# A change to a kernel

A Trainium2 kernel in Tile. Each change is traced through the code before it is run; then its result is given, and at the end why.

## The inputs

From the reference program:

~~~python
D_MODEL = 1024
BATCH = 1
SEQ = 256
DEPTH = 2
GRID_W = 64
CTX_LEN = 256
D_FF = 2816
CONV_WIDTH = 31
CONV_PAD = (CONV_WIDTH - 1) // 2
N_Q_HEADS = 16
N_KV_HEADS = 4
HEAD_DIM = 64
WINDOW = 128
BLOCK = 128
ROPE_BASE = 10000.0
NORM_EPS = 1e-6
N_MOD = 9
N_CONV_LAYERS = (DEPTH + 1) // 2
N_ATTN_LAYERS = DEPTH // 2
Q_DIM = N_Q_HEADS * HEAD_DIM
KV_DIM = N_KV_HEADS * HEAD_DIM
kernel_name = "hybrid_conv_swa_macaron_prefix_trunk"
_drawn_inputs = setup_inputs
def setup_inputs(seed: int = 0) -> dict:
    key = jax.random.key(seed)
    ks = jax.random.split(key, 32)
    f32 = jnp.float32
    def nrm(k, shape, s):
        return jax.random.normal(k, shape, f32) * s
    D, F = D_MODEL, D_FF
    NC, NA = N_CONV_LAYERS, N_ATTN_LAYERS
    return {
        "x": nrm(ks[0], (BATCH, SEQ, D), 1.0),
        "c": nrm(ks[1], (BATCH, D), 1.0),
        "ctx": nrm(ks[2], (BATCH, CTX_LEN, D), 1.0),
        "c_ctx": nrm(ks[3], (D,), 1.0),
        "norm_g": 1.0 + nrm(ks[4], (DEPTH, 3, D), 0.05),
        "ada_w": nrm(ks[5], (DEPTH, D, N_MOD * D), D ** -0.5),
        "ada_b": nrm(ks[6], (DEPTH, N_MOD * D), 0.02),
        "ffn1_wi": nrm(ks[7], (DEPTH, D, 2 * F), D ** -0.5),
        "ffn1_wo": nrm(ks[8], (DEPTH, F, D), F ** -0.5),
        "ffn2_wi": nrm(ks[9], (DEPTH, D, 2 * F), D ** -0.5),
        "ffn2_wo": nrm(ks[10], (DEPTH, F, D), F ** -0.5),
        "conv_pw1_w": nrm(ks[11], (NC, D, 2 * D), D ** -0.5),
        "conv_pw1_b": nrm(ks[12], (NC, 2 * D), 0.02),
        "conv_dw_w": nrm(ks[13], (NC, CONV_WIDTH, D), CONV_WIDTH ** -0.5),
        "conv_dw_b": nrm(ks[14], (NC, D), 0.02),
        "conv_ln_g": 1.0 + nrm(ks[15], (NC, D), 0.05),
        "conv_ln_b": nrm(ks[16], (NC, D), 0.02),
        "conv_pw2_w": nrm(ks[17], (NC, D, D), D ** -0.5),
        "conv_pw2_b": nrm(ks[18], (NC, D), 0.02),
        "attn_w_qkv": nrm(ks[19], (NA, D, Q_DIM + 2 * KV_DIM), D ** -0.5),
        "attn_w_o": nrm(ks[20], (NA, Q_DIM, D), Q_DIM ** -0.5),
        "attn_sink": nrm(ks[21], (NA, N_Q_HEADS), 1.0),
        "final_g": 1.0 + nrm(ks[22], (D,), 0.05),
    }
def setup_inputs(seed=0):
    import zlib
    import numpy as np
    out = dict(_drawn_inputs(seed))
    spreads = {}
    factors = {'conv_pw1_b': 8.0,
     'conv_dw_b': 5.915,
     'conv_ln_g': 2.692,
     'conv_ln_b': 7.995,
     'conv_pw2_b': 4.608,
     'attn_sink': 24.715}
    for name, (base, spread) in spreads.items():
        noise = np.random.default_rng([zlib.crc32(name.encode()), seed]).standard_normal(out[name].shape)
        drawn = base * np.exp(spread * noise) if base else spread * noise
        out[name] = __import__('jax').numpy.asarray(drawn.astype(out[name].dtype))
    for name, factor in factors.items():
        out[name] = (out[name] * factor).astype(out[name].dtype)
    return out
~~~

## The kernel

This version passes the check below. Parts that the changes do not touch are left out, as marked.

~~~python
from contextlib import ExitStack
from itertools import chain
import numpy as np
import concourse.bass as bass
import concourse.tile as tile
from concourse import mybir
from concourse.masks import make_identity
from concourse._compat import with_exitstack
F32 = mybir.dt.float32
F32R = mybir.dt.float32r
BF16 = mybir.dt.bfloat16
AF = mybir.ActivationFunctionType
ALU = mybir.AluOpType
P = 128
D = 1024
CT = D // P
T = 256
NFF = 22
GROUPS = ((0, 8), (8, 15), (15, 22))
CW = 31
UW = T + CW - 1
EPS = 1e-6
# ... lines 23 to 40 stand in the diff
        "x505 A4 X3 x606 N3 E5 C2 x604 D0 O0 A5 X4 x606 N4 e6 C3 L0 A6 X5 x702 N5 E6 C4 h0 x703 D1 O1 A7 X6 x702 N6 "
        "C5 L0 x703 A8 X7 x703 N7 C6 h0 x703 D2 O2 A9 X8 W00 N8 e7 C7 A10 X9 W01 N9 E7 C8 W02 D3 O3 A11 X10 W10 N10 "
        "C9 L0 W11 A12 X11 W03 N11 C10 h0 W12 D4 O4 A13 X12 W04 N12 C11 f0 W13 A14 X13 W14 N13 C12 W20 D5 O5 A15 X14 "
# ... lines 44 to 50 stand in the diff
QP = range(6)
SEQ = ("c1 g00 g10 c1 g20 c2 g01 g11 g21 c1 w12 x00 y00 w1 x01 y01 w5 x10 q0 x11 y10 w2 y11 d0 q1 a0 w1 r0 d1 b0 "
       "s00 r1 V00 s10 V10 h0 u00 R0 R1 u10 w8 n00 a1 o00 n01 s20 b1 o01 V20 h1 n02 u20 m10 a2 o02 m11 b2 h2 s01 "
       "Z01 c1 m12 a3 m20 b3 h3 s11 z11 c2 f4 m21 m22 s21 z21 a4 m30 b4 h4 m31 m32 a5 m40 b5 h5 m41 m42 a6 m50 b6 "
       "h6 L4 m51 m52 a7 m60 b7 h7 m61 m62 m70 m71 m72")
NQ = 34
# ... lines 57 to 70 stand in the diff
CTX = slice(T, 2 * T)
SL = (LAT, CTX)
O_ADAB = 0
O_NG = O_ADAB + 144
O_PW1B = O_NG + 48
O_DWW = O_PW1B + 16
O_DWB = O_DWW + CT * CW
O_LNG = O_DWB + 8
O_LNB = O_LNG + 8
O_PW2B = O_LNB + 8
O_FG = O_PW2B + 8
O_CC = O_FG + 8
O_DWBP = O_CC + 16
N_PAR = O_DWBP + len(PC) * PH
@with_exitstack
def trunk(ctx, tc, a, out):
    nc = tc.nc
    const = ctx.enter_context(tc.tile_pool(name="const", bufs=1))
    rawp = ctx.enter_context(tc.tile_pool(name="rawp", bufs=2))
    hip = ctx.enter_context(tc.tile_pool(name="hip", bufs=4))
    lop = ctx.enter_context(tc.tile_pool(name="lop", bufs=4))
    adap = ctx.enter_context(tc.tile_pool(name="adap", bufs=3))
    work = ctx.enter_context(tc.tile_pool(name="work", bufs=2))
    small = ctx.enter_context(tc.tile_pool(name="small", bufs=2))
    hp = ctx.enter_context(tc.tile_pool(name="hp", bufs=1))
    mp = ctx.enter_context(tc.tile_pool(name="mp", bufs=1))
    ps = ctx.enter_context(tc.tile_pool(name="ps", bufs=5, space=bass.MemoryType.PSUM))
    pv = ctx.enter_context(tc.tile_pool(name="pv", bufs=1, space=bass.MemoryType.PSUM))
    pn = ctx.enter_context(tc.tile_pool(name="pn", bufs=2, space=bass.MemoryType.PSUM))
    par = const.tile([P, N_PAR], F32, name="par")
# ... lines 101 to 104 left out
    srow = const.tile([P, 2, D], F32, name="srow")
    junk = const.tile([P, D], BF16, name="junk")
# ... lines 107 to 116 left out
    nc.sync.dma_start(out=par, in_=a["par"])
    make_identity(nc, ident)
    nc.vector.memset(ones, 1.0)
    nc.vector.memset(k1024, 1.0 / D)
# ... lines 121 to 123 left out
    def pcol(off, i):
        return par[:, off + i:off + i + 1]
# ... lines 126 to 130 left out
    def fetch(n):
        while len(raws) < min(n, len(stream)):
# ... lines 133 to 135 left out
            raws.append(raw)
    def load_half(q):
        i = len(got) if q == 0 else len(got) - 1
        ap, sz, eng = stream[i]
        if q == 0:
            fetch(i + 1)
            got.append((hip.tile([P, 2048], F32R, tag="hi", name="hi"), lop.tile([P, 2048], F32R, tag="lo", name="lo")))
        raw, (hi, lo) = raws[i], got[i]
        h = sz // 2
        nc.scalar.activation(out=hi[:, q * h:(q + 1) * h], in_=raw[:, q * h:(q + 1) * h], func=AF.Copy)
        m = h if eng is nc.vector else h // 2
        for z in range(q * h, (q + 1) * h, m):
            eng.tensor_tensor(out=lo[:, z:z + m], in0=raw[:, z:z + m], in1=hi.bitcast(F32)[:, z:z + m], op=ALU.subtract)
        if q:
            raws[i] = None
            fetch(i + 2)
    def load(n):
        while len(got) < min(n, len(stream)):
# ... lines 154 to 158 left out
            hi = hip.tile([P, 2048], F32R, tag="hi", name="hi")
            lo = lop.tile([P, 2048], F32R, tag="lo", name="lo")
            hf = hi.bitcast(F32)
            h = sz // (4 if i >= len(stream) - NQ else 2)
            m = h if eng is nc.vector else sz // 4
            for q in range(0, sz, h):
                w = h
                nc.scalar.activation(out=hi[:, q:q + w], in_=raw[:, q:q + w], func=AF.Copy)
                for z in range(q, q + w, m):
                    e = min(z + m, q + w)
                    eng.tensor_tensor(out=lo[:, z:e], in0=raw[:, z:e], in1=hf[:, z:e], op=ALU.subtract)
            got.append((hi, lo))
# ... lines 171 to 174 left out
        load(i + 1 + ahead)
        b = got[i]
        got[i] = None
        return b
    def add(aps, pool=()):
        for k, (ap, sz) in enumerate(aps):
            stream.append((ap, sz, nc.gpsimd if k in pool else nc.vector))
    def add_ffn(l, w, pool):
        aps = []
        for gi, (lo_, hi_) in enumerate(GROUPS):
            aps += [(a[f"wi{w}_{l}"][j], 2048) for j in range(lo_, hi_)]
            aps += [(a[f"wo{w}_{l}_{gi}"][cp], 2 * (hi_ - lo_) * P) for cp in range(4)]
        add(aps, pool)
# ... lines 188 to 194 stand in the diff
    add([(a["qkv"][i], 2048) for i in range(6)], QP)
    add([(a["wo"][i], 2048) for i in range(4)], range(3))
    add_ffn(1, 2, EDGE[2:])
    def mm3(o, wh, wl, xh, xl, first, last):
        nc.tensor.matmul(o, wh, xh, start=first, stop=False)
        nc.tensor.matmul(o, wh, xl, start=False, stop=False)
        return nc.tensor.matmul(o, wl, xh, start=False, stop=last)
    def split(src, hi, lo, hif):
        i_ = nc.scalar.activation(out=hi, in_=src, func=AF.Copy)
        return i_, nc.vector.tensor_tensor(out=lo, in0=src, in1=hif, op=ALU.subtract)
    todo = [(0, t) for t in range(16, 72)] + [(1, t) for t in range(72)]
    LATONLY = set((1, t) for t in range(40, 72))
    done = [0]
    def ada(n):
        for _ in range(n):
# ... lines 210 to 213 left out
            wt = adap.tile([P, D], F32, tag="adaw", name="adaw")
            nc.sync.dma_start(out=wt, in_=a[f"adaT{l}"][t])
            for s in range(1 if (l, t) in LATONLY else 2):
                nc.vector.tensor_tensor_reduce(
                    out=junk, in0=wt, in1=srow[:, s, :], scale=1.0, scalar=pcol(O_ADAB, 72 * l + t),
                    op0=ALU.mult, op1=ALU.add, accum_out=cols[l][:, t, s:s + 1])
# ... lines 220 to 224 left out
    def accum(s, c, tail=False):
        if c == 0:
            nc.scalar.activation(out=acc[s], in_=X[:, c, SL[s]], func=AF.Square)
        else:
            sq = work.tile([P, T], F32, tag="sq", name="sq")
# ... lines 230 to 232 left out
            nc.vector.tensor_tensor(out=acc[s], in0=acc[s], in1=sq, op=ALU.add)
    def bcast(cl, dst):
        dg = small.tile([P, 2, P], F32, tag="dg", name="dg")
        for b in range(2):
            nc.vector.tensor_scalar(out=dg[:, b], in0=ident, scalar1=cl[:, b:b + 1], scalar2=None, op0=ALU.mult)
        return nc.tensor.matmul(dst[:, 0:2 * P], ones, dg.rearrange("p b k -> p (b k)"), start=True, stop=True)
    powed = [None]
    def rstd_root(s, sq=None):
        parts = [acc[s]] if sq is None else [acc[s], sq]
# ... lines 242 to 246 left out
    def root_of(pc):
        v = small.tile([P, 2], F32, tag="v", name="v")
        nc.vector.tensor_scalar(out=v, in0=pc[:, 0:2], scalar1=EPS, scalar2=None, op0=ALU.add)
# ... lines 250 to 252 left out
    def rstd(s, sq=None, r=None):
        r = rstd_root(s, sq) if r is None else r
        R = pn.tile([P, 512], F32, tag="pn", name="pn")
        bcast(r, R)
        return R
    coef = {}
    def coefs(l, i):
        if (l, i) not in coef:
            ada_until(l, 24 * i + 16)
            A = small.tile([P, CT, 2], F32, tag="A", name="A")
            ns = 1 if (l, i) == (1, 2) else 2
            for s in range(ns):
                nc.vector.scalar_tensor_tensor(
                    out=A[:, :, s], in0=cols[l][:, 24 * i + 8:24 * i + 16, s], scalar=1.0,
                    in1=par[:, O_NG + 24 * l + 8 * i:O_NG + 24 * l + 8 * i + 8], op0=ALU.add, op1=ALU.mult)
            coef[l, i] = A
        return coef[l, i]
    def norm(s, l, i, r=None):
        coefs(l, i)
        with tc.high_priority(offset=HP):
            R = rstd(s) if r is None else r
            for c in range(CT):
                modulate(s, c, l, i, R[:, :T])
    def modulate_a(s, c, l, i, R, two=0):
# ... lines 277 to 298 left out
    XG = []
    def ffn(l, i, streams, pre_ctx, mid, per_block, begun=None, later=None):
# ... lines 301 to 316 left out
        def glu(blk, kk, sl, inter):
            hi, lo = blk
# ... lines 319 to 334 left out
        def glu_end(g, u, kk, sl):
            n = sl.stop - sl.start
            sg = work.tile([P, 512], F32, tag="sg", name="sg")
            nc.scalar.activation(out=sg[:, :n], in_=g[:, :n], func=AF.Silu)
            mt = work.tile([P, 512], F32, tag="mt", name="mt")
            nc.vector.tensor_tensor(out=mt[:, :n], in0=sg[:, :n], in1=u[:, :n], op=ALU.mult)
            order[0] = split(mt[:, :n], MH[:, kk, sl], ML[:, kk, sl], MHf[:, kk, sl])[1]
        def outp(blk, n, cp, sl, gate, last):
            nonlocal fin
            hi, lo = blk
            w_ = sl.stop - sl.start
            for cc in range(2):
                c = 2 * cp + cc
                o_ = ps.tile([P, 512], F32, tag="ps", name="o")
# ... lines 349 to 351 left out
                for s in streams:
                    if SL[s].start >= sl.start and SL[s].stop <= sl.stop:
                        order[0] = residual(s, c, o_[:, SL[s].start - sl.start:SL[s].stop - sl.start], gate[:, c, s:s + 1])
                        if last:
                            fin = accum(s, c, len(streams) == 1)
                            if len(streams) == 1:
                                if c % 4 == 0:
                                    XG.append(adap.tile([P, 4, T], F32, tag="adaw", name="XG"))
# ... lines 360 to 408 left out
    R0 = work.tile([P, 2, T], F32, tag="mt", name="R0")
    sel = const.tile([P, 2], F32, name="sel")
    A0 = small.tile([P, CT, 2], F32, tag="A", name="A")
    coef[0, 0] = A0
    b1 = const.tile([P, CT], F32, name="b1")
# ... lines 414 to 417 left out
        for _ in range(n):
            nc.tensor.matmul(gu[2][1][:, 0:P], ones, ident, start=True, stop=True)
    def load_chunk():
        j = len(chunks)
        if j in (0, 2, 6):
            big.append(mp.tile([P, 2, CT, 256], F32, tag=("mh", "ml", None, "mh")[j // 2], name="ch"))
# ... lines 424 to 444 left out
        asb = work.tile([P, 512], F32, tag="sg", name="asb")
# ... lines 446 to 464 left out
    def first_mm(c, k, z=(0, 3)):
        hi, lo = hb[k]
# ... lines 467 to 472 left out
    with tc.manual_schedule(engines=MS):
# ... lines 474 to 477 left out
        for q in (2, 3):
            nc.vector.tensor_tensor(out=sel, in0=sel, in1=ident[:, 32 * q:32 * q + 2], op=ALU.add)
# ... lines 480 to 483 left out
        xx = [(hip, lop)[s].tile([P, CT, T], F32, tag=("hi", "lo")[s], name="xx") for s in range(2)]
        rs = [const.tile([P, 2], F32, name=f"r{s}") for s in range(2)]
        def squares(v):
# ... lines 487 to 490 left out
            nc.vector.tensor_tensor(out=z[:, c + 2:c + 4], in0=xs[:, 2:], in1=xs[:, 2:], op=ALU.mult)
            nc.vector.tensor_tensor(out=z[:, c:c + 2], in0=z[:, c:c + 2], in1=z[:, c + 2:c + 4], op=ALU.add)
# ... lines 493 to 501 left out
        def root(s):
            r = rs[s]
            nc.vector.tensor_reduce(out=r, in_=pc[:, 4 * s:4 * s + 4].rearrange("p (b h) -> p b h", h=2),
                                    axis=mybir.AxisListType.X, op=ALU.add)
            nc.gpsimd.tensor_tensor(out=r, in0=r, in1=nhalf[:, 0:2], op=ALU.pow)
        dgs = []
        def diag(s):
            dgs.append(small.tile([P, 2, P], F32, tag="dg", name="dg"))
            nc.vector.tensor_tensor(out=dgs[s], in0=ident[:, None, :].to_broadcast([P, 2, P]),
                                    in1=rs[s][:, :, None].to_broadcast([P, 2, P]), op=ALU.mult)
        def spread(s):
            nc.tensor.matmul(gu[2][0][:, SL[s]], ones, dgs[s].rearrange("p b k -> p (b k)"), start=True, stop=True)
        def keep(s):
            nc.scalar.activation(out=R0[:, s], in_=gu[2][0][:, SL[s]], func=AF.Copy)
        def fetch0(v):
            i, z = v // 10, v % 10
            if z == 0:
                if i == 2:
                    raws.append([adap.tile([P, 2, 512], F32, tag="adaw", name="rawz") for _ in range(2)])
                else:
                    t = rawp.tile([P, 2048], F32, tag="raw", name="raw")
                    raws.append([by_kt(t)[:, q] for q in range(2)])
            nc.sync.dma_start(out=raws[i][z], in_=by_kt(stream[i][0])[:, z])
        def split0(k, v):
            i, z = v // 10, v % 10
            if z == 0 and k == "s":
                got.append((hip.tile([P, 2048], F32R, tag="hi", name="hi"), lop.tile([P, 2048], F32R, tag="lo", name="lo")))
                hb.append(got[i])
                used[0] += 1
            hi, lo = (by_kt(t)[:, z] for t in hb[i])
            hf = by_kt(hb[i][0].bitcast(F32))[:, z]
            raw = raws[i][z]
            if k == "s":
                nc.scalar.activation(out=hi, in_=raw, func=AF.Copy)
                return
            for q in (0, 1) if k in "zZ" else ((0,) if k in "uU" else (1,)):
                eng = nc.vector if k in "zuv" else nc.gpsimd
                eng.tensor_tensor(out=lo[:, q], in0=raw[:, q], in1=hf[:, q], op=ALU.subtract)
            if z == 1:
                got[i] = None
        ops = {"x": squares, "y": sums, "q": root, "d": diag, "r": spread, "R": keep, "s": lambda v: split0("s", v), **{k: (lambda v, k=k: split0(k, v)) for k in "zuvZUV"}, "w": warm, "a": cols_a, "b": cols_b, "h": modulate2,
               "m": lambda v: first_mm(v // 10, v % 10), "f": fetch, "g": fetch0,
               "n": lambda v: first_mm(v // 10, v % 10, (0, 2)), "o": lambda v: first_mm(v // 10, v % 10, (2, 3)), "c": lambda v: [load_chunk() for _ in range(v)],
               "L": load}
        for t in SEQ.split():
            ops[t[0]](int(t[1:]))
        pc = xx = None
        nc.sync.dma_start(out=srow[:, 0, :], in_=a["c"].broadcast_to([P, D]))
        nc.sync.dma_start(out=srow[:, 1, :], in_=a["cctx"].broadcast_to([P, D]))
        nc.sync.dma_start(out=sink, in_=a["sink"].broadcast_to([P, 16]))
        nc.scalar.activation(out=srow, in_=srow, func=AF.Silu)
        nc.vector.tensor_scalar(out=sink8, in0=sink, scalar1=8.0, scalar2=None, op0=ALU.mult)
    chunks = big = hb = None
    ffn(0, 0, (0, 1), pre_ctx=None, mid=lambda: norm(0, 0, 1), per_block=lambda: ada(2 + (done[0] < 6)), begun=gu)
    Dt = mp.tile([P, CT, 2 * T], F32, tag="mh", name="Dt")
    U = mp.tile([P, CT, max(2 * UW, 2 * PH * UQ)], F32, tag="ml", name="U")
# ... lines 558 to 565 stand in the diff
        for kt in kts:
            for blk, u, g in cs:
                hi, lo = blk
# ... lines 569 to 588 stand in the diff
                q = slice(SL[s].start - sl.start, SL[s].stop - sl.start)
                nc.vector.scalar_tensor_tensor(out=UV[:, c, s, 15:15 + T], in0=u[:, q], scalar=pcol(O_PW1B, c), in1=sg[:, q],
                                               op0=ALU.add, op1=ALU.mult)
    def wk(c, k):
        return pcol(O_DWW, c * CW + k)
    def dview(c, a_, b_):
        return Dt[:, c, a_ * T:b_ * T].rearrange("p (s t) -> p s t", t=T)
    lag = []
    def stats(c, a_, b_):
        q = slice(a_ * T, b_ * T)
        d = Dt[:, c, q]
        if c == 0:
            nc.vector.tensor_copy(out=S1, in_=d)
            nc.scalar.activation(out=accj, in_=d, func=AF.Square)
            return
        nc.vector.tensor_tensor(out=S1[:, q], in0=S1[:, q], in1=d, op=ALU.add)
        sq = work.tile([P, 512], F32, tag="sg", name="sqj")
        nc.scalar.activation(out=sq[:, q], in_=d, func=AF.Square)
        lag.append([LAG, lambda: nc.vector.tensor_tensor(out=accj[:, q], in0=accj[:, q], in1=sq[:, q], op=ALU.add)])
# ... lines 608 to 613 left out
    def taps_v(c, a_, b_, ks=0):
        At = pv.tile([P, 512], F32, tag="pv", name="A").rearrange("p (s t) -> p s t", t=T)
        def src(k, z=slice(a_, b_)):
            return UV[:, c, z, k:k + T]
        def taps(k0, k1, z=slice(a_, b_)):
            for k in range(k0, k1):
                d = At[:, z]
                if k == 0:
                    nc.vector.tensor_scalar(out=d, in0=src(k, z), scalar1=wk(c, k), scalar2=None, op0=ALU.mult)
                else:
                    nc.vector.scalar_tensor_tensor(out=d, in0=src(k, z), scalar=wk(c, k), in1=d, op0=ALU.mult, op1=ALU.add)
                yield
        if ks:
            for s in range(2):
                yield from taps(0, ks, slice(s, s + 1))
        yield from taps(ks, CW)
        d, e = dview(c, a_, b_), At[:, a_:b_]
        ended.add(c)
        if c == 0:
            nc.vector.tensor_scalar(out=d, in0=e, scalar1=pcol(O_DWB, c), scalar2=None, op0=ALU.add)
            return
        nc.vector.scalar_tensor_tensor(out=d, in0=e, scalar=pcol(O_DWB, c), in1=K0[:, a_ * T:b_ * T].rearrange("p (s t) -> p s t", t=T),
                                       op0=ALU.add, op1=ALU.subtract)
        yield
        stats(c, a_, b_)
    def taps_p(c, a_, b_):
        def some(a_, b_, k0, k1):
            n = b_ - a_
            A_ = dview(c, a_, b_)
            if k0 == 1:
                nc.scalar.activation(out=A_, in_=UV[:, c, a_:b_, 0:T], func=AF.Identity, scale=wk(c, 0), bias=pcol(O_DWB, c))
            for k in range(k0, k1, 2):
                pr = adap.tile([P, 2, 2, T], F32, tag="adaw", name="pr")
                for q in range(2):
                    nc.scalar.activation(out=pr[:, q, :n], in_=UV[:, c, a_:b_, k + q:k + q + T], func=AF.Copy, scale=wk(c, k + q))
                for q in range(2):
                    nc.gpsimd.tensor_tensor(out=A_, in0=A_, in1=pr[:, q, :n], op=ALU.add)
                yield
        if KP:
            for s in range(a_, b_):
                yield from some(s, s + 1, 1, 1 + 2 * KP)
        yield from some(a_, b_, 1 + 2 * KP, CW)
        q = slice(a_ * T, b_ * T)
        nc.gpsimd.tensor_tensor(out=Dt[:, c, q], in0=Dt[:, c, q], in1=K0[:, q], op=ALU.subtract)
    class Queue:
        def __init__(self):
            self.gens = []
        def pump(self, n):
            while n > 0 and self.gens:
                try:
                    next(self.gens[0])
                    n -= 1
                    if self is qv:
                        step()
# ... lines 668 to 719 stand in the diff
        for z, o in ((S1[:, SL[s]], 0), (acc[s], 2)):
            for b in range(2):
                nc.tensor.matmul(pc[:, o + b:o + b + 1], z[:, b * P:(b + 1) * P], k1024, start=True, stop=True)
        return pc
    def ln_root(pc):
        m = small.tile([P, 2], F32, tag="mr", name="m")
        nc.vector.tensor_copy(out=m, in_=pc[:, 0:2])
        v = small.tile([P, 2], F32, tag="v", name="v")
        nc.vector.tensor_tensor(out=v, in0=m, in1=m, op=ALU.mult)
        nc.vector.scalar_tensor_tensor(out=v, in0=pc[:, 2:4], scalar=EPS, in1=v, op0=ALU.add, op1=ALU.subtract)
        r = small.tile([P, 2], F32, tag="r", name="r")
        nc.gpsimd.tensor_tensor(out=r, in0=v, in1=nhalf[:, 0:2], op=ALU.pow)
        return m, r
    def ln_scale(s, c, R):
        t2 = work.tile([P, T], F32, tag="t2", name="t2")
        nc.vector.tensor_tensor(out=t2, in0=Dt[:, c, SL[s]], in1=R[:, T:], op=ALU.subtract)
        nc.vector.tensor_tensor(out=t2, in0=t2, in1=R[:, :T], op=ALU.mult)
        y = work.tile([P, T], F32, tag="sq", name="sq")
        nc.scalar.activation(out=y, in_=t2, func=AF.Silu, scale=pcol(O_LNG, c), bias=pcol(O_LNB, c))
        nc.scalar.activation(out=HH[:, c, SL[s]], in_=y, func=AF.Copy)
        return y
    def ln_low(s, c, y):
        nc.vector.tensor_tensor(out=HL[:, c, SL[s]], in0=y, in1=HHf[:, c, SL[s]], op=ALU.subtract)
    def ln(s):
        with tc.high_priority(offset=HP):
            m, r = ln_root(ln_stat(s))
            R = pn.tile([P, 512], F32, tag="pn", name="pn")
            bcast(m, R[:, T:])
            bcast(r, R)
            for c in range(CT):
                ln_low(s, c, ln_scale(s, c, R))
    def proj(blk, cp, s, gate, bias):
        hi, lo = blk
        for cc in range(2):
            c = 2 * cp + cc
            o_ = ps.tile([P, 512], F32, tag="ps", name="o")
            for kt in range(CT):
                o = (cc * 8 + kt) * P
                mm3(o_[:, :T], hi[:, o:o + P], lo[:, o:o + P], HH[:, kt, SL[s]], HL[:, kt, SL[s]], kt == 0, kt == 7)
            if bias is None:
                residual(s, c, o_[:, :T], gate[:, c, s:s + 1])
            else:
                y = work.tile([P, 512], F32, tag="mt", name="y")[:, :T]
                nc.scalar.activation(out=y, in_=o_[:, :T], func=AF.Identity, bias=pcol(bias, c), scale=1.0)
# ... lines 764 to 770 stand in the diff
        return [ps.tile([P, 512], F32, tag="ps", name="ug") for _ in range(2)]
    def take():
        i = used[0]
        used[0] += 1
        b = got[i]
        got[i] = None
        return b
    load(used[0] + 2)
    with tc.manual_schedule(engines=MS):
        st = {}
        both = slice(0, 2 * T)
        def put(k, *v):
            st[k] = v[0] if len(v) == 1 else v
        def begin(c, sl):
            st["g", c] = [take() if sl != CTX else st.pop(("w", c)), *new_ug()]
# ... lines 786 to 792 left out
        def ctx_(c):
            begin(c, CTX)
            pw1_mm([st["g", c]], range(8), CTX)
        def full(c):
            begin(c, both)
            pw1_mm([st["g", c]], range(8), both)
        def end(c, sl):
            _, u, g = st.pop(("g", c))
            pw1_end(u, g, c, sl)
        def spot():
            R = st["R"] = pn.tile([P, 512], F32, tag="pn", name="pn")
            bcast(st.pop("r"), R)
# ... lines 805 to 807 left out
        def shift():
            while 0 not in ended:
                qv.pump(1)
            pk = pn.tile([P, 512], F32, tag="pn", name="pn")
            nc.tensor.matmul(pk, ones, Dt[:, 0, :], start=True, stop=True)
            nc.scalar.activation(out=K0, in_=pk, func=AF.Copy, scale=1.0 / P)
        def first_stats():
            nc.vector.tensor_tensor(out=Dt[:, 0, :], in0=Dt[:, 0, :], in1=K0, op=ALU.subtract)
            stats(0, 0, 2)
        def tap(c, n):
            gen = st.setdefault(("t", c), taps_t(c))
            for _ in range(n):
                next(gen, None)
        def closed():
            qv.pump(99)
            step(9)
        def root():
            st["m"], st["r"] = ln_root(st.pop("pc"))
            st["R"] = pn.tile([P, 512], F32, tag="pn", name="pn")
        ops = {
            "A": lat, "r": lambda _: put("r", rstd_root(1)), "B": lambda _: spot(),
# ... lines 829 to 837 stand in the diff
            "o": lambda c: ln_low(0, c, st.pop(("n", c)))}
        for t in SEQ2.split():
# ... lines 840 to 846 stand in the diff
    pb = [block(ahead=3 - k) for k in range(4)]
    for cp in range(4):
        proj(pb[cp], cp, 0, g2, O_PW2B)
    norm(0, 0, 2)
    for cp in range(4):
        proj(pb[cp], cp, 1, g2, O_PW2B)
    pb = None
    left = {}
    ffn(0, 2, (0, 1), pre_ctx=lambda: norm(1, 0, 2), mid=lambda: norm(0, 1, 0),
        per_block=lambda: ada(1 + (done[0] < 56)))
    ffn(1, 0, (0, 1), pre_ctx=lambda: norm(1, 1, 0), mid=None, per_block=lambda: ada(2), later=left)
    rest = {}
    def left_mm(c):
        o_ = rest[c] = ps.tile([P, 512], F32, tag="ps", name="o")
        (hi, lo), n = left["b"][c // 2 - 2], left["n"]
        for kk in range(n):
            o = (c % 2 * n + kk) * P
            mm3(o_[:, :T], hi[:, o:o + P], lo[:, o:o + P], left["H"][:, kk, CTX], left["L"][:, kk, CTX], kk == 0, kk == n - 1)
            yield
    def left_square(c):
        residual(1, c, rest.pop(c)[:, :T], left["g"][:, c, 1:2])
        rest["sq", c] = work.tile([P, T], F32, tag="sq", name="sq")
# ... lines 869 to 878 left out
    cs = work.tile([P, 512], F32, tag="sg", name="cs")
# ... lines 880 to 884 left out
    g2 = cols[1][:, 40:48, :]
# ... lines 886 to 888 left out
    def qkv_bank(k):
        QH, QL = qk
        QHf = QH.bitcast(F32)
        if k in (1, 3):
            z = slice(0, T) if k == 1 else slice(T, 512)
# ... lines 894 to 897 left out
    def keep_room():
        left.clear()
        qk.extend(mp.tile([P, 3072], F32R, tag=g, name="Q" + g[1].upper()) for g in ("mh", "ml"))
    def qkv_mm(k):
        if k not in (3, 5):
            blk = take()
# ... lines 904 to 907 left out
        hi, lo = blk
        bank = banks[k] = (ps if k < 3 else pn).tile([P, 512], F32, tag="ps" if k < 3 else "pn", name="o")
        sl = SL[1] if k in (3, 5) else SL[0]
        for q, kt in [(q, kt) for kt in range(CT) for q in range(2)] if k == 0 else [(q, kt) for q in range(2) for kt in range(CT)]:
                d = bank[:, q * T:(q + 1) * T]
                if k == 0:
                    o = (q * 8 + kt) * P
                    mm3(d, hi[:, o:o + P], lo[:, o:o + P], HH[:, kt, sl], HL[:, kt, sl], kt + q == 0, kt + q == CT)
                elif k in (4, 5):
                    tk = slice(sl.start + q * P, sl.start + (q + 1) * P)
                    o = kt * T
                    mm3(d, HH[:, kt, tk], HL[:, kt, tk], hi[:, o:o + T], lo[:, o:o + T], kt == 0, kt == 7)
                else:
                    o = (q * 8 + kt) * P
                    mm3(d, hi[:, o:o + P], lo[:, o:o + P], HH[:, kt, sl], HL[:, kt, sl], kt == 0, kt == 7)
                yield
    banks, gens = {}, {}
    def pump(v):
# ... lines 926 to 928 left out
        for _ in range(n):
# ... lines 930 to 947 left out
    for _ in range(3):
        z = adap.tile([P, 2, 520], F32, tag="adaw", name="S")
        homes.append([z[:, h, :513] for h in range(2)])
    homes.append([work.tile([P, 528], F32, tag="mt", name="S")[:, :513] for _ in range(2)])
# ... lines 952 to 987 left out
            PT[t % 2] = (hip, lop)[t % 2].tile([P, 4, 512], F32, tag=("hi", "lo")[t % 2], name="PT")
# ... lines 989 to 998 left out
    ov = pv.tile([P, 2, T], F32, tag="pv", name="ov")
# ... lines 1000 to 1011 left out
        (hi, lo), o_ = acc_wo[3]
# ... lines 1013 to 1018 left out
        (hi, lo), o_ = acc_wo[cp]
# ... lines 1020 to 1023 left out
    def out_end(c):
        o_ = acc_wo[c // 2][1] if c % 2 == 0 else acc_wo.pop(c // 2)[1]
        residual(0, c, o_[:, c % 2 * T:(c % 2 + 1) * T], g2[:, c, 0:1])
        if c < 4:
            if c == 2:
                st["sg"] = work.tile([P, 512], F32, tag="sg", name="sq")
# ... lines 1030 to 1034 left out
    def out_sum(c):
        if c == 0:
            sqs.append(pn.tile([P, 512], F32, tag="pn", name="pn"))
        for b in range(2):
            nc.tensor.matmul(sqs[-1][:, b:b + 1], sqs[c][:, b * P:(b + 1) * P], k1024, start=c + b == 0, stop=c + b == CT)
    def out_spread():
        st["R"] = pn.tile([P, 512], F32, tag="pn", name="pn")
        bcast(st["root"], st["R"])
    def busy(n):
        for _ in range(n):
            nc.tensor.matmul(ov[:, 0, 0:P], ones, ident, start=True, stop=True)
    def take():
        i = used[0]
        used[0] += 1
        b = got[i]
        got[i] = None
        return b
    with tc.manual_schedule(engines=MS):
        st = {}
        def spot():
            st["R"] = pn.tile([P, 512], F32, tag="pn", name="pn")
# ... lines 1056 to 1070 left out
        def left_pump(v):
            c, n = v // 100, v % 100
            gen = rest.setdefault(("mm", c), left_mm(c))
            for _ in range(n):
                next(gen)
        ops = {"x": pump, "r": lambda _: st.update(r=root_of(rest.pop("pc"))), "B": lambda _: spot(), "a": mod_a,
               "b": lambda c: modulate_b(1, c, *st.pop(("a", c))), "e": turn, "E": keep_qkv, "t": lambda _: exp_table(),
               "A": scores, "X": exps, "N": shares, "C": shares_t, "D": values, "O": keep_values,
               "T": left_pump, "I": left_square, "J": left_sum, "U": lambda _: st.update(rl=rstd_root(0)), "V": lambda _: lat_spread(),
               "M": mod_lat, "K": lambda c: modulate_b(0, c, *st.pop(("l", c))),
               "W": lambda v: out_mm(v // 10, v % 10), "y": out_last, "Z": out_end, "p": out_sum,
               "Q": lambda _: st.update(root=root_of(sqs[-1])), "R": lambda _: out_spread(), "w": busy,
               "f": lambda _: fetch(len(got) + 2), "L": lambda _: load_half(0), "h": lambda _: load_half(1)}
        for t in SEQ3.split():
            ops[t[0]](int(t[1:] or 0))
        root = st["R"]
        sqs.clear()
        z = st = ov = homes = msk = cos2 = sin2 = cs = None
# ... lines 1089 to 1092 left out
    R = rstd(0, sq)
    for c, eng in FIN:
        xg = XG[c // 4][:, c % 4:c % 4 + 2]
        eng = nc.gpsimd if eng else nc.vector
        eng.tensor_tensor(out=xg, in0=xg, in1=R[:, None, :T].to_broadcast([P, 2, T]), op=ALU.mult)
        nc.sync.dma_start(out=out[:, c:c + 2], in_=xg)
def _cols(v):
    return np.asarray(v).reshape(-1, P).T
def _lhs(w, tiles):
    k = w.shape[0] // P
    w = w.reshape(k, P, -1, P)[:, :, tiles]
    return w.transpose(1, 2, 0, 3).reshape(P, -1)
def _rope_consts():
    pos = np.arange(T)
    inv = (np.float32(10000.0) ** (-np.arange(16, dtype=np.float32) / np.float32(16))).astype(np.float32)
    row = (pos // 64).astype(np.float32)
    col = (pos % 64).astype(np.float32)
    ang = np.stack([row[:, None] * inv, col[:, None] * inv], axis=1)
    cos, sin = np.cos(ang), np.sin(ang)
    C = np.zeros((64, T), np.float32)
    S = np.zeros((64, T), np.float32)
    for ax in range(2):
        for hf in range(2):
            d = ax * 32 + hf * 16
            C[d:d + 16] = cos[:, ax].T
            S[d:d + 16] = sin[:, ax].T if hf else -sin[:, ax].T
    return np.concatenate([C, C]), np.concatenate([S, S])
def _consts():
    i = np.arange(P)[:, None, None] + P * np.arange(2)[None, :, None]
    j = np.arange(512)[None, None, :]
    m = np.where((j < T) & (np.abs(i - j) > 128), np.float32(NEG), np.float32(0)).astype(np.float32)
    C, S = _rope_consts()
    return np.concatenate([m.reshape(P, 1024), C, S], axis=1).astype(np.float32)
def _arrays(i):
    i = {k: np.asarray(v) for k, v in i.items()}
    a = {}
    xx = np.concatenate([i["x"][0], i["ctx"][0]], axis=0).T
    a["x"] = xx.reshape(CT, P, 2, T).transpose(2, 1, 0, 3)
    a["c"] = i["c"].reshape(1, D)
    a["cctx"] = i["c_ctx"].reshape(1, D)
    cc = np.stack([i["c"][0], i["c_ctx"]], axis=1).reshape(CT, P, 2).transpose(1, 0, 2).reshape(P, 16)
    bp = np.tile(i["conv_dw_b"][0].reshape(CT, PH, CH)[list(PC)].reshape(-1, 1, CH), (1, PH, 1)).reshape(-1, P).T
    a["par"] = np.concatenate([
        _cols(i["ada_b"].reshape(-1)), _cols(i["norm_g"].reshape(-1)), _cols(i["conv_pw1_b"][0]),
        i["conv_dw_w"][0].reshape(CW, CT, P).transpose(2, 1, 0).reshape(P, CT * CW), _cols(i["conv_dw_b"][0]),
        _cols(i["conv_ln_g"][0]), _cols(i["conv_ln_b"][0]), _cols(i["conv_pw2_b"][0]), _cols(i["final_g"]), cc, bp], axis=1)
    a["ada0"] = i["ada_w"][0][:, :2048].reshape(CT, P, 2, CT, P).transpose(3, 1, 0, 2, 4).reshape(CT, P, CT, 256)
    for l in range(2):
        a[f"adaT{l}"] = i["ada_w"][l].T.reshape(72, P, D)
        for w in (1, 2):
            wi = i[f"ffn{w}_wi"][l].reshape(CT, P, 2, NFF, P)
            a[f"wi{w}_{l}"] = wi.transpose(3, 1, 2, 0, 4).reshape(NFF, P, 2048)
            wo = i[f"ffn{w}_wo"][l]
            for g, (j0, j1) in enumerate(GROUPS):
                a[f"wo{w}_{l}_{g}"] = np.stack([_lhs(wo[j0 * P:j1 * P], [2 * q, 2 * q + 1]) for q in range(4)])
    a["pw1"] = np.stack([_lhs(i["conv_pw1_w"][0], [c, 8 + c]) for c in range(8)])
    dwd = np.zeros((len(PC), PH, J, PH, CH, PH, CH), np.float32)
    w = i["conv_dw_w"][0].reshape(CW, CT, PH, CH)[:, list(PC)]
    ch = np.arange(CH)
# ... lines 1152 to 1165 stand in the diff
    q = wq[:, :1024].reshape(D, 16, 64)[:, heads].reshape(D, 1024)
    blocks = [_lhs(q, [2 * b, 2 * b + 1]) for b in range(4)]
    blocks[1:1] = [_lhs(wq[:, 1024:1280], [0, 1])]
    blocks[3:3] = [wq[:, 1280:].reshape(CT, P, T).transpose(1, 0, 2).reshape(P, 2048)]
    a["qkv"] = np.stack(blocks)
    wo = i["attn_w_o"][0].reshape(16, 64, D)[heads].reshape(D, D)
    a["wo"] = np.stack([_lhs(wo, [2 * q, 2 * q + 1]) for q in range(4)])
    a["sink"] = i["attn_sink"][0][heads].reshape(1, 16)
    a["cst"] = _consts()
    return {k: np.ascontiguousarray(v) for k, v in a.items()}
def _build(nc, arrays):
    aps = {k: nc.dram_tensor(f"in_{k}", v.shape, mybir.dt.from_np(v.dtype), kind="ExternalInput").ap()
           for k, v in arrays.items()}
# ... lines 1179 to 1181 left out
def kernel(**inputs):
# ... lines 1183 to 1188 left out
    o = np.asarray(r.results[0]["out_0"])
    return np.ascontiguousarray(o.transpose(2, 1, 0).reshape(1, T, D))
~~~

## The check

Each version is built for the chip and then run in the instruction-level simulator with its race detector on. The run must end, and the outputs must be finite and agree with the reference within bounds. A version can fail by a data race, a semaphore race, a deadlock, NaN or inf, wrong values, a read of memory that it has not written, or a refusal by the build. The simulator fills memory that was never written with NaN and refuses most reads of bytes that still belong to an earlier tile. Tile gives a tile its slot at its first write; tiles of one tag take their slots in the order in which the code first writes them, while other ready work may be reordered; a deadlock over slots is found when the kernel is built. The race detector takes semaphore waits and drains, with what follows from them, as order. Queue order serves between TensorE's matmuls and transposes, except in the row-tile case below; on another engine it does not order a compute instruction's write after an earlier compute instruction's read, whatever the distance. It also counts as data races, when nothing orders them, two engines on one PSUM bank and 32-partition quadrant, reads included; two matmuls from different row tiles of one tiling mode into one bank and quadrant; and two Pool instructions in which different Q7 cores both read or both write the same 16 partitions, the cores being counted from each operand's start partition. A wait on an engine's compute instruction covers its earlier compute instructions. Most reads of SBUF or PSUM bytes last written under another tensor's name are refused, padding included.

## Change 1, to the kernel above

~~~diff
--- before.py
+++ after.py
@@ -23,18 +23,15 @@
 NEG = -1.0e30
 HP = 400
 LNF = (9, 3)
-SEQ2 = ("A0 A1 A2 r A3 A4 B d0 A5 L a3 a0 A6 b3 b0 h a5 a2 a1 b5 L b2 b1 a4 a6 a7 b4 b6 A7 b7 h l1 l0 R1 v1 "
-        "v1 v1 C1 C0 L v1 m1 v1 v1 v1 R1 R1 v1 v1 m0 v1 R1 v1 v1 v1 v1 R1 v1 P2 v1 v1 v1 v1 P3 v1 v1 v1 v1 v1 "
-        "v1 v1 v1 v1 v1 R1 v1 v1 v1 v1 R1 v1 v1 h v1 v1 R1 E2 v1 v1 L v1 v1 v1 v1 v1 h v1 R1 v1 v1 L R1 v1 v1 "
-        "R1 v1 v1 v1 h v1 L K v1 R1 v1 v1 v1 v1 v1 v1 v1 v1 D v1 v1 v1 h v1 R1 v1 v1 R1 v1 v1 v1 v1 v1 v1 v1 "
-        "v1 E3 R1 v1 v1 v1 P4 L P5 v1 R1 E5 v1 S5 P6 v1 h v1 E4 P7 v1 v1 S4 T504 v1 v1 v1 L T504 T504 R1 v1 "
-        "T504 v1 E6 h v1 R1 L R1 T504 v1 v1 v1 v1 v1 v1 v1 v1 v1 v1 v1 h v1 S6 v1 T504 v1 v1 v1 v1 v1 R1 T604 "
-        "v1 R1 v1 T604 v1 L T504 v1 v1 v1 v1 v1 T604 v1 v1 v1 R1 E7 v1 T604 h L Q1 S7 h T604 T504 v1 v1 R1 "
-        "T604 v1 T604 v1 v1 z3 v1 G5 d1 F502 L h T704 v1 v1 v1 T704 T604 v1 G6 T704 v1 v1 v1 T704 v1 L T704 "
-        "v1 z3 v1 T704 v1 v1 T704 T704 v1 F602 v1 h z3 H70 F701 z3 v1 T404 R1 v1 v1 v1 v1 R1 s R1 z3 q v1 v1 "
-        "R1 v1 z3 v1 v1 L v1 z3 v1 v1 v1 h v1 R1 v1 v1 T404 H71 M v1 W T404 v1 z3 v1 T404 v1 n0 n1 v1 R1 v1 "
-        "v1 v1 o0 L n2 v1 v1 v1 o1 v1 z3 n3 v1 T404 v1 T404 o2 z3 v1 n5 o3 v1 v1 h v1 n4 z3 R1 o5 v1 T404 "
-        "T404 n6 F712 v1 v1 v1 o4 v1 n7 o6 F412 o7 v1 z3 v1 v1")
+SEQ2 = ("A0 A1 A2 r A3 A4 B d0 A5 L a3 a0 A6 b3 b0 h a5 a2 a1 b5 L b2 b1 a4 a6 a7 b4 b6 A7 b7 h l1 l0 R1 v1 v1 v1 "
+        "C1 C0 L v1 m1 v1 v1 v1 R1 R1 v1 v1 m0 v1 R1 v1 v1 v1 v1 R1 v1 P2 v1 v1 v1 v1 w w P3 h v1 v1 v1 v1 v1 v1 "
+        "v1 v1 R1 v1 v1 v1 E2 L v1 v1 v1 h v1 v1 v1 w w P4 v1 v1 v1 R1 v1 v1 v1 v1 E3 R1 v1 v1 L v1 v1 S304 v1 v1 "
+        "v1 R1 v1 v1 v1 h v1 v1 v1 R1 v1 v1 v1 K v1 T312 v1 R1 T312 w v1 v1 v1 T312 w v1 D w E4 v1 v1 R1 L v1 S404 "
+        "v1 v1 h v1 R1 v1 P5 v1 v1 R1 v1 v1 v1 G304 v1 v1 R1 F302 v1 v1 v1 z3 T412 w v1 T412 w v1 v1 T412 w R1 v1 "
+        "E5 L S504 v1 h v1 v1 R1 P6 v1 v1 v1 G404 v1 v1 R1 F402 v1 T512 w z3 v1 v1 T512 w v1 R1 T512 w E6 L S604 "
+        "v1 v1 h R1 P7 v1 v1 G504 R1 z3 v1 F502 T612 w R1 z3 v1 v1 T612 w v1 v1 E7 S704 T612 d1 w R1 v1 Q1 v1 G604 "
+        "F602 z3 z3 T712 L T712 T712 h H70 F701 z3 s q M W n0 n1 o0 n2 o1 L n3 o2 n4 o3 h n5 o4 n6 o5 n7 o6 o7 H71 "
+        "F712 z9")
 SEQ3 = ("T406 U T401 T504 V I4 T503 J4 M0 M1 K0 M2 I5 T607 J5 K1 M3 K2 M4 I6 K3 T707 J6 M5 K4 M6 I7 K5 x008 J7 r M7 "
         "K6 K7 L0 x008 x104 B a0 a1 b0 a2 b1 a3 b2 x104 h0 a4 b3 a5 b4 x108 a6 b5 a7 b6 b7 e0 x208 E0 e1 L0 x208 E1 "
         "x308 h0 x308 E3 t0 A0 e2 L0 x402 A1 X0 x404 N0 E2 h0 x406 A2 X1 x404 N1 E4 C0 L0 x506 A3 X2 x505 N2 C1 h0 "
@@ -44,7 +41,6 @@
         "W21 N14 C13 W22 X15 W05 N15 C14 W23 W24 D6 O6 W15 C15 W25 W06 W16 D7 O7 L0 W26 W07 W17 W27 h0 Z0 Z1 Z2 Z3 "
         "Z4 y0 Z5 p0 p1 p2 p3 p4 Z6 L0 y1 p5 p6 Z7 p7 Q w7 R h0 w5")
 LP1 = range(8)
-LPD = range(8)
 KS, KP = 20, 5
 LAG = 3
 Q = (0, 1)
@@ -57,14 +53,14 @@
 AH = (2, 2, 2, 3)
 FIN = ((0, 0), (2, 0), (4, 0), (6, 0))
 NFF0 = 3
-PC = (5, 6, 7)
-HALF = 4
-PH = 2
+PC = (3, 4, 5, 6, 7)
+NV = 3
+PH = 4
 CH = P // PH
 TQ = T // PH
 J = (CW - 2 + PH) // PH + 1
 UQ = TQ + J - 1
-UN = {2: 16, 4: 12}[PH]
+UN = 12
 NU = PH * J // UN
 MS = {getattr(mybir.EngineType, e) for e in ("SP", "PE", "Pool", "Activation", "DVE")}
 LAT = slice(0, T)
@@ -188,7 +184,6 @@
     EDGE = (0, 1, 2, 30, 31, 32, 33)
     add_ffn(0, 1, tuple(range(4, 30, 2)) + EDGE[3:])
     add([(a["pw1"][i], 2048) for i in range(8)], LP1)
-    add([(a["dwd"][k], UN * P) for k in range(NU * len(PC) + 2)], LPD)
     add([(a["pw2"][i], 2048) for i in range(4)], range(4))
     add_ffn(0, 2, range(34))
     add_ffn(1, 1, range(34))
@@ -558,8 +553,9 @@
     UV = U[:, :, :2 * UW].rearrange("p c (s w) -> p c s w", s=2)
     UP = U[:, :, :2 * PH * UQ].rearrange("p c (h s w) -> p c h s w", h=PH, s=2)
     for z in (slice(0, 15), slice(15 + T, UW)):
-        nc.gpsimd.memset(UV[:, :HALF + 1, :, z], 0.0)
-    nc.gpsimd.memset(U[:, HALF + 1:], 0.0)
+        nc.gpsimd.memset(UV[:, :NV, :, z], 0.0)
+    for z in (slice(0, J // 2), slice(J // 2 + TQ, UQ)):
+        nc.gpsimd.memset(U[:, NV:].rearrange("p c (x w) -> p c x w", w=UQ)[:, :, :, z], 0.0)
     SK = adap.tile([P, 2, 2 * T], F32, tag="adaw", name="SK")
     S1, K0 = SK[:, 0], SK[:, 1]
     def pw1_mm(cs, kts, sl, first=True):
@@ -569,20 +565,20 @@
                 for q, dst in enumerate((u, g)):
                     o = (q * 8 + kt) * P
                     mm3(dst[:, :sl.stop - sl.start], hi[:, o:o + P], lo[:, o:o + P], HH[:, kt, sl], HL[:, kt, sl], kt == 0, kt == 7)
+    flat = {}
+    def phases(c, h0, h1):
+        for h in range(h0, h1):
+            z = flat[c][h * CH:(h + 1) * CH].rearrange("p (s t) -> p s t", t=T)
+            for q in range(PH):
+                nc.scalar.activation(out=UP[q * CH:(q + 1) * CH, c, h, :, J // 2:J // 2 + TQ], in_=z[:, :, q::PH], func=AF.Copy)
     def pw1_end(u, g, c, sl):
         n = sl.stop - sl.start
         sg = work.tile([P, 512], F32, tag="sg", name="sg")
         nc.scalar.activation(out=sg[:, :n], in_=g[:, :n], func=AF.Sigmoid, bias=pcol(O_PW1B, 8 + c), scale=1.0)
         if c in PC:
-            u2, g2 = (v.rearrange("p (s t) -> p s t", t=T) for v in (u, sg))
-            for h in range(PH):
-                r = slice(h * CH, (h + 1) * CH)
-                for q in range(PH):
-                    t0 = (q - 15) % PH
-                    i0 = (15 + t0) // PH
-                    nc.vector.scalar_tensor_tensor(
-                        out=UP[q * CH:(q + 1) * CH, c, h, :, i0:i0 + TQ], in0=u2[r, :, t0::PH],
-                        scalar=par[r, O_PW1B + c:O_PW1B + c + 1], in1=g2[r, :, t0::PH], op0=ALU.add, op1=ALU.mult)
+            z = work.tile([P, 512], F32, tag="mt", name="z")
+            nc.vector.scalar_tensor_tensor(out=z, in0=u, scalar=pcol(O_PW1B, c), in1=sg, op0=ALU.add, op1=ALU.mult)
+            flat[c] = z
             return
         for s in range(2):
             if SL[s].start >= sl.start and SL[s].stop <= sl.stop:
@@ -668,52 +664,35 @@
                 except StopIteration:
                     self.gens.pop(0)
     qv, qp = Queue(), Queue()
-    UHL = []
-    def upart(z, c):
-        if c == HALF:
-            return z[:, len(PC) * 2 * PH * UQ:][:, :UW]
-        i = PC.index(c) * 2 * PH * UQ
-        return z[:, i:i + 2 * PH * UQ].rearrange("p (h s w) -> p h s w", h=PH, s=2)
-    def split_u(c):
-        if not UHL:
-            UHL.append(hip.tile([P, 2048], F32R, tag="hi", name="UH"))
-            UHL.append(lop.tile([P, 2048], F32R, tag="lo", name="UL"))
-        split(UV[:, HALF, 1] if c == HALF else UP[:, c], upart(UHL[0], c), upart(UHL[1], c), upart(UHL[0].bitcast(F32), c))
+    dws = []
+    def dw_load():
+        k = len(dws)
+        if k == NU * len(PC):
+            return
+        z = (hip, lop)[k % 2].tile([P, UN * P], F32, tag=("hi", "lo")[k % 2], name="dw")
+        nc.sync.dma_start(out=z, in_=a["dwd"][k])
+        dws.append(z)
     def taps_t(c):
         o_ = ps.tile([P, 512], F32, tag="ps", name="o")
         gone[c] = ov = o_.rearrange("p (h s t) -> p h s t", h=PH, s=2)
-        uh, ul = (upart(z, c) for z in UHL)
-        if c == HALF:
-            for k in range(CW):
-                if k % UN == 0:
-                    hi, lo = take()
-                w = slice(k % UN * P, k % UN * P + P)
-                mm3(o_[:, :T], hi[:, w], lo[:, w], uh[:, k:k + T], ul[:, k:k + T], k == 0, k == CW - 1)
-                yield
-            return
         for v in range(PH * J):
             h, j = v // J, v % J
             if v % UN == 0:
-                hi, lo = take()
-            w = slice(v % UN * P, v % UN * P + P)
-            mm3(ov[:, h], hi[:, w], lo[:, w], uh[:, h, :, j:j + TQ], ul[:, h, :, j:j + TQ], j == 0, j == J - 1)
+                k = NU * PC.index(c) + v // UN
+                w, dws[k] = dws[k], None
+            nc.tensor.matmul(ov[:, h], w[:, v % UN * P:v % UN * P + P], UP[:, c, h, :, j:j + TQ], start=j == 0, stop=j == J - 1)
             yield
     gone = {}
-    def spread(c, half=None):
-        for s in range(2) if half is None else (half,):
-            for h in range(PH):
-                d = Dt[h * CH:(h + 1) * CH, c, s * T:(s + 1) * T].rearrange("p (t q) -> p t q", q=PH)
-                for p in range(PH):
-                    r = slice(p * CH, (p + 1) * CH)
-                    b = O_DWBP + PC.index(c) * PH + h
-                    nc.scalar.activation(out=d[:, :, p], in_=gone[c][r, h, s], func=AF.Identity, bias=par[r, b:b + 1], scale=1.0)
+    def spread(c, h0, h1, s0=0, s1=2):
+        for h in range(h0, h1):
+            d = Dt[h * CH:(h + 1) * CH, c, s0 * T:s1 * T].rearrange("p (s t q) -> p s t q", s=s1 - s0, q=PH)
+            for p in range(PH):
+                r = slice(p * CH, (p + 1) * CH)
+                b = O_DWBP + PC.index(c) * PH + h
+                nc.scalar.activation(out=d[:, :, :, p], in_=gone[c][r, h, s0:s1], func=AF.Identity, bias=par[r, b:b + 1], scale=1.0)
     def centre(c, a_, b_):
         q = slice(a_ * T, b_ * T)
-        if c == HALF:
-            nc.vector.scalar_tensor_tensor(out=Dt[:, c, q], in0=gone[c].rearrange("p h s t -> p (h s t)")[:, :T],
-                                           scalar=pcol(O_DWB, c), in1=K0[:, q], op0=ALU.add, op1=ALU.subtract)
-        else:
-            nc.vector.tensor_tensor(out=Dt[:, c, q], in0=Dt[:, c, q], in1=K0[:, q], op=ALU.subtract)
+        nc.vector.tensor_tensor(out=Dt[:, c, q], in0=Dt[:, c, q], in1=K0[:, q], op=ALU.subtract)
         stats(c, a_, b_)
     def ln_stat(s):
         pc = pn.tile([P, 512], F32, tag="pn", name="pn")
@@ -764,7 +743,7 @@
                 residual(s, c, y, gate[:, c, s:s + 1])
             fin = accum(s, c, bias is None)
         return fin
-    qv.gens += [taps_v(0, 0, 2, KS), taps_v(2, 0, 2), taps_v(3, 0, 2), taps_v(4, 0, 1)]
+    qv.gens += [taps_v(0, 0, 2, KS), taps_v(2, 0, 2)]
     qp.gens += [taps_p(1, 0, 2)]
     coefs(0, 1)
     def new_ug():
@@ -829,9 +808,9 @@
             "a": lambda c: put(("a", c), *modulate_a(1, c, 0, 1, st["R"][:, :T], 1)),
             "b": lambda c: modulate_b(1, c, *st.pop(("a", c))),
             "l": lambda c: end(c, LAT), "m": lambda c: end(c, CTX), "E": lambda c: end(c, both),
-            "C": ctx_, "P": full, "S": split_u, "v": qv.pump, "R": qp.pump, "L": lambda _: load_half(0), "h": lambda _: load_half(1),
+            "C": ctx_, "P": full, "S": lambda v: phases(v // 100, v // 10 % 10, v % 10), "w": lambda _: dw_load(), "v": qv.pump, "R": qp.pump, "L": lambda _: load_half(0), "h": lambda _: load_half(1),
             "d": lambda v: ready(AF.Silu, ones[:, 0:1]) if v else ready(AF.Sigmoid, HHf[:, CT - 1, 0:1]), "K": lambda _: shift(), "D": lambda _: first_stats(),
-            "T": lambda v: tap(v // 100, v % 100), "G": lambda c: spread(c), "H": lambda v: spread(v // 10, v % 10),
+            "T": lambda v: tap(v // 100, v % 100), "G": lambda v: spread(v // 100, v // 10 % 10, v % 10), "H": lambda v: spread(v // 10, 0, PH, v % 10, v % 10 + 1),
             "F": lambda v: centre(v // 100, v // 10 % 10, v % 10), "Q": lambda c: stats(c, 0, 2), "z": step,
             "s": lambda _: (closed(), put("pc", ln_stat(0))), "q": lambda _: root(), "M": lambda _: bcast(st["m"], st["R"][:, T:]),
             "W": lambda _: bcast(st["r"], st["R"]), "n": lambda c: put(("n", c), ln_scale(0, c, st["R"])),
@@ -840,7 +819,8 @@
             ops[t[0]](int(t[1:] or 0))
         assert not qv.gens and not qp.gens and not lag
         st = None
-    UHL.clear()
+    dws.clear()
+    flat.clear()
     ln(1)
     ada_until(0, 64)
     g2 = cols[0][:, 40:48, :]
@@ -1152,14 +1132,11 @@
     for j in range(J):
         for q in range(PH):
             for p in range(PH):
-                k = PH * j + q - p
+                k = PH * (j - J // 2) + q - p + CW // 2
                 if 0 <= k < CW:
                     dwd[:, :, j, q, ch, p, ch] = w[k]
     dwd = dwd.reshape(len(PC), NU, UN, P, P).transpose(0, 1, 3, 2, 4)
-    diag = np.zeros((2, P, 16, P), np.float32)
-    for k in range(CW):
-        diag[k // 16, np.arange(P), k % 16, np.arange(P)] = i["conv_dw_w"][0, k, HALF * P:(HALF + 1) * P]
-    a["dwd"] = np.concatenate([dwd.reshape(-1, P, UN * P), diag.reshape(-1, P, UN * P)])
+    a["dwd"] = dwd.reshape(-1, P, UN * P)
     a["pw2"] = np.stack([_lhs(i["conv_pw2_w"][0], [2 * q, 2 * q + 1]) for q in range(4)])
     heads = [4 * (2 * (t // 4) + h) + t % 4 for t in range(8) for h in range(2)]
     wq = i["attn_w_qkv"][0]
~~~

### Trace

1. The diff, hunk by hunk.
 - SEQ2 is rewritten, with a new op `w`.
 - LPD is removed. PC becomes (3..7), and HALF gives way to NV=3. PH=4 gives CH=32, TQ=64, J=33//4+1=9, UQ=72, UN=12, NU=3.
 - The `dwd` blocks leave the weight stream.
 - The border memsets of U change.
 - `phases` and `flat` are new. `pw1_end` writes an SBUF tile of tag "mt".
 - `dw_load` puts F32 tiles in tags "hi" and "lo". `taps_t` uses fp32 matmuls, and `spread` and `centre` are rewritten.
 - `qv.gens` loses channels 3 and 4. The ops table and the clears change.
 - The host `dwd` formula and shape change.

2. Does U stay initialized? Its row is max(572, 576)=576 floats, growth of 128 bytes per partition over 572. `U[:, NV:]` splits into 8 rows of 72. The memsets write 0..3 and 68..71, and `phases` writes `J // 2:J // 2 + TQ` = 4..67. Taps read j..j+63 for j=0..8, so 0..71. Channels 0..2 keep 15+256+15 through UV. Every byte read is written, under U's own name. `par` grows by 14 columns, 56 bytes.

3. Is the convolution arithmetic right? `phases` puts time 4i+q of channel h*32+ch at partition q*32+ch, index 4+i. A tap reads index i+j, which is time 4(i+j-4)+q. The output time is 4i+p. So k-15 = 4(j-4)+q-p, and the host has `PH * (j - J // 2) + q - p + CW // 2`, which is the same. At j=0, k is at most 2; at j=8 it is at least 28; k-15+p spans -15..18, and quotients -4..4 cover it. The index `[:, :, j, q, ch, p, ch]` is adjacent, with result (5,4,32), matching `w[k]`. Size: 36*128*128 per channel reshapes to 3 blocks of 12, and `a["dwd"]` is (15,128,1536), the tile's `UN * P`.

4. Output mapping. `ov[:, h]` is [128,2,64]. `spread` reads quadrant p of `gone[c][r, h, s0:s1]` and writes quadrant h of Dt at step 4, phase p. Bias column `PC.index(c) * PH + h` at partition p*32+ch comes from the tile by (1, PH, 1), so it holds the bias of h*32+ch. It shares the input's partitions. All starts are multiples of 32.

5. PSUM bits. The four h groups share one bank, and each opens with `start=j == 0`. By the Trainium skill's PSUM page that clears the bits of the whole bank but not the data. Group h ends at j=8 before h+1 opens, so no open sum loses its bits. One bank holds 4*2*64=512 floats exactly.

6. Do the new ops come in a legal order? E3 precedes S304, S304 precedes the three T312, and G304 then F302 follow; likewise for 4, 5, 6. For 7: E7, S704, three T712, H70, F701, later H71, F712. Each channel takes 3*12=36 taps. H70 decodes to s 0..1, H71 to 1..2. Statistics: D for 0, Q1 for 1, the generator for 2, then F302, F402, F502, F602 and F701/F712. All are present.

7. Counting pumps. `taps_p` yields 5+5+10=20 times, so a 21st R1 is needed to close. SEQ2 holds 23 R1; the 21st stands right after G504, before Q1 and after K. The `qp.gens` assertion holds. `closed` empties qv. Channel 0 needs about 52 pumps, and about 61 come before K. D comes at about 67, and channel 2 reaches its statistics after 80. E2 comes at about 31, before channel 2's taps. Latent taps of channel 0 start after l0, and m0 comes after 9 pumps, below the 20 of the first half. `z9` drains F712's lag; the body of `step` is left out.

8. Weight order. `w` appears 16 times; the last finds k=15 and returns. Tile k = 3*index+v//12: dw0..2 serve channel 3, dw3..5 channel 4. Two loads precede P3, two precede P4, and later ones follow taps, always ahead of use. L occurs ten times, after two loaded blocks, giving 8 pw1 plus 4 pw2, with each h paired. `used[0]` advances by 8, to the first pw2 block.

9. Slots in "hi" (four). After C0 and L: b2,b3,b4. After P2 and `w w`: b3,b4,dw0. After E2 L: b4,b5,dw0. Next w: b4,b5,dw0,dw2. P4 frees b4, and L takes b6: four. After the T312s: b5,b6,dw4,dw6. Now `E4 v1 v1 R1 L` asks for b7, a fifth, while P5, the last reader of b5, comes later. Is this a cycle?

10. The ACT copy of L(b7) waits for P5 on PE. P5 needs b5, whose h is done; HH/HL, done; and two "ps" slots. Channel 4's u and g are read by E4, which stands before L on ACT and DVE; channel 3's bank is the only other live one of five. No PE instruction between T312 and P5 waits on S404 or anything behind L. So P5 runs, b5 frees, and L continues. "lo" has b5,b6,dw3,dw5 and resolves the same way; dw7 is written after b7's lo, once T412 has used dw3. It is a stall, provided the build lets PE advance while ACT waits.

11. The pattern repeats at L(b8) before P6 (b6,b7,dw6,dw8) and L(b9) before P7 (b7,b8,dw10,dw12). E5 and E6 stand ahead of those L on ACT, and S504/S604 are not inputs of P6/P7. For b10, T712 has freed dw12: b8,b9,dw14,b10 is four. b11 finds b8,b9,b10. No cycle.

12. Do Python references pin tiles (`flat`, a suspended generator's `w`)? The earlier version suspended each 32-tap generator on its last pair and kept UHL as well. That is four pairs, with more blocks still to load, and it passed. Release therefore follows accessors. "mt" has two slots: flat[3] ends at S304 before E4, and so on.

13. PSUM "ps": P2 and P3 together hold four. From P4 on, in code order, at most one tap bank plus two u/g, or four u/g without a tap bank; G304 precedes T412 and G404 precedes T512. Within five.

14. Operands: the fp32 stationary 128x128 and moving [128,2,64] are legal. The dw tile is fully written by its DMA. `phases` is an ACT copy from SBUF to SBUF, quadrant to quadrant. No Pool instruction touches PSUM. Cross-engine order over U, Dt and the banks comes from tracked accesses.

15. Weighing: arithmetic, initialization and counts close. The riskiest place is the fifth "hi"/"lo" tile at L(b7), L(b8), L(b9). It closes on P5, P6 and P7 needing nothing issued behind those L. The remaining doubt is how the builder treats that wait. A pass is the forecast, with deadlock the runner-up.

Verdict before the run: it passes the check (chance of passing: 75 in 100).

### Result

The version passed the check.

## Why change 1 passed

A near version deadlocked:

~~~text
DeadlockException: Deadlock detected!
Tile sg_3978 (needed by I-3979, InstActivation from kernel.py::576) is waiting for a slot of tag 'sg' (without tag= or offset=, a tile's tag is its name) of pool 'work' (bufs=2); all of that tag's slots are held by sqj_3799, sqj_3928.
If the tiles on a line above must be live at the same time, raise bufs= for their tag or give some of them another tag.
  line 1163, in kernel: _build(nc, arrays)
  line 1156, in _build: with tile.TileContext(nc, schedule_with_timeline_sim=True) as tc:
~~~

From that version to this one:

~~~diff
--- before.py
+++ after.py
@@ -25,11 +25,12 @@
 LNF = (9, 3)
 SEQ2 = ("A0 A1 A2 r A3 A4 B d0 A5 L a3 a0 A6 b3 b0 h a5 a2 a1 b5 L b2 b1 a4 a6 a7 b4 b6 A7 b7 h l1 l0 R1 v1 v1 v1 "
-        "C1 C0 L v1 m1 v1 v1 v1 R1 R1 v1 v1 m0 v1 R1 v1 v1 v1 v1 R1 v1 P2 v1 v1 v1 v1 w w P3 v1 v1 v1 v1 v1 v1 v1 "
-        "v1 R1 v1 v1 v1 E2 L v1 v1 v1 h v1 v1 v1 w w P4 v1 v1 v1 R1 v1 v1 v1 v1 E3 R1 v1 v1 L v1 v1 S304 v1 v1 v1 "
-        "R1 v1 v1 v1 h v1 v1 v1 R1 v1 v1 v1 K v1 T312 v1 R1 T312 w v1 v1 v1 T312 w v1 D w E4 v1 v1 R1 L v1 S404 v1 "
-        "v1 h v1 R1 v1 P5 v1 v1 R1 v1 v1 v1 G304 v1 v1 R1 F302 v1 v1 v1 T412 w v1 T412 w v1 v1 T412 w R1 v1 E5 L "
-        "S504 v1 h v1 v1 R1 P6 v1 v1 v1 G404 v1 v1 R1 F402 v1 T512 w v1 v1 T512 w v1 R1 T512 w E6 L S604 v1 v1 h "
-        "R1 P7 v1 v1 G504 R1 z3 v1 F502 T612 w R1 v1 v1 T612 w v1 v1 E7 S704 T612 d1 w R1 v1 Q1 v1 G604 F602 z3 "
-        "T712 L T712 T712 h H70 F701 z3 s q M W n0 n1 o0 n2 o1 L n3 o2 n4 o3 h n5 o4 n6 o5 n7 o6 o7 H71 F712 z9")
+        "C1 C0 L v1 m1 v1 v1 v1 R1 R1 v1 v1 m0 v1 R1 v1 v1 v1 v1 R1 v1 P2 v1 v1 v1 v1 w w P3 h v1 v1 v1 v1 v1 v1 "
+        "v1 v1 R1 v1 v1 v1 E2 L v1 v1 v1 h v1 v1 v1 w w P4 v1 v1 v1 R1 v1 v1 v1 v1 E3 R1 v1 v1 L v1 v1 S304 v1 v1 "
+        "v1 R1 v1 v1 v1 h v1 v1 v1 R1 v1 v1 v1 K v1 T312 v1 R1 T312 w v1 v1 v1 T312 w v1 D w E4 v1 v1 R1 L v1 S404 "
+        "v1 v1 h v1 R1 v1 P5 v1 v1 R1 v1 v1 v1 G304 v1 v1 R1 F302 v1 v1 v1 z3 T412 w v1 T412 w v1 v1 T412 w R1 v1 "
+        "E5 L S504 v1 h v1 v1 R1 P6 v1 v1 v1 G404 v1 v1 R1 F402 v1 T512 w z3 v1 v1 T512 w v1 R1 T512 w E6 L S604 "
+        "v1 v1 h R1 P7 v1 v1 G504 R1 z3 v1 F502 T612 w R1 z3 v1 v1 T612 w v1 v1 E7 S704 T612 d1 w R1 v1 Q1 v1 G604 "
+        "F602 z3 z3 T712 L T712 T712 h H70 F701 z3 s q M W n0 n1 o0 n2 o1 L n3 o2 n4 o3 h n5 o4 n6 o5 n7 o6 o7 H71 "
+        "F712 z9")
 SEQ3 = ("T406 U T401 T504 V I4 T503 J4 M0 M1 K0 M2 I5 T607 J5 K1 M3 K2 M4 I6 K3 T707 J6 M5 K4 M6 I7 K5 x008 J7 r M7 "
         "K6 K7 L0 x008 x104 B a0 a1 b0 a2 b1 a3 b2 x104 h0 a4 b3 a5 b4 x108 a6 b5 a7 b6 b7 e0 x208 E0 e1 L0 x208 E1 "
~~~

The tightest place is tag "sg" of `work` (bufs=2). `stats` allocates an "sg" tile there (`name="sqj"`) and defers its last reader, the add into `accj`, through `lag.append([LAG, ...])`. The deferred add is issued by `step`, whose body is left out. `pump` steps only after a successful `next`. When `taps_v(2, 0, 2)` ends, `stats` runs in the call that raises StopIteration, and later `v1` tokens find no generator.

Recount: channel 0 yields 51 times and channel 2 yields 32 times, so the 84th `v1` issues channel 2's square. It stands between the second and the third T412, after the z3 behind F302. E5 can still take the second slot. F402 then adds a second square. In the near version nothing steps before E6, and its Sigmoid in `pw1_end` needs a third slot. The message says exactly this: sg_3978 waits while sqj_3799 and sqj_3928 hold both slots. They are likely the squares of channels 2 and 4, with E6 as the requester. The id gaps fit: P6 alone issues 48 matmuls between the squares, and three T512 issue 36 after the second.

The passing order has `F402 v1 T512 w z3`, which issues the deferred adds ahead of E6. The rule comes from the message: a slot stays held until its tile's last access. Under `tc.manual_schedule` a listed engine keeps code order, so when pending adds hold every slot of the tag, one of them must be written before the DVE instruction that waits for the next request's tile.

On a chip. No chip run of this version is shown, and a pass in the simulator leaves that open.

The trace in hindsight. The outcome was right, but the closest risk was missed. Steps 9 to 11 decided the forecast on "hi"/"lo". Tag "sg" was never counted, and step 7 mentions the lag only at F712.

Recounts: exactly 59 `v1` precede K and 65 precede D, two fewer than step 7's rough figures, and channel 2's statistics fall in the 84th. There are 23 R1, 16 `w` and ten L, as stated.

The pass settles that the builder accepts the stalls at L before P5, P6 and P7 (step 15's doubt), and that suspended generators pin no tile harmfully (step 12, an inference). Step 7 on `z9` rested on the left-out body of `step`. Which deferred adds the z3 after F302 issues is not shown, and leaving out that one alone was not run.

To carry over. When generators leave a queue whose pumping also issues deferred reads, find the pump at which it runs empty. From there, count the tiles the pending reads hold against the tag's bufs at each later request.
